# A change to a kernel

A Trainium2 kernel in Tile. Each change is traced through the code before it is run; then its result is given, and at the end why.

## The inputs

From the reference program:

~~~python
D_MODEL = 2048
BATCH = 1
SEQ = 256
DEPTH = 2
GRID_W = 64
CTX_LEN = 256
HEAD_DIM = 128
H_A = 4
WIN_H = 8
WIN_W = 16
H_B = 8
KV_B = 2
H_C = 4
DC = HEAD_DIM // 2
Q_BLOCK = 128
ROPE_THETA = 10000.0
EPS = 1e-6
A_W = H_A * HEAD_DIM
B_QW = H_B * HEAD_DIM
B_KW = KV_B * HEAD_DIM
C_W = H_C * HEAD_DIM
GATE_W = 3 * D_MODEL
SPLITS = (A_W, A_W, A_W, A_W, B_QW, B_KW, B_KW, B_QW, C_W, C_W, C_W, C_W, GATE_W)
N_IN = sum(SPLITS)
kernel_name = "hybrid_natten_gqa_diffattn_prefix_dit"
_drawn_inputs = setup_inputs
def setup_inputs(seed: int = 0) -> dict:
    key = jax.random.key(seed)
    ks = jax.random.split(key, 24)
    f32 = jnp.float32
    sd = D_MODEL ** -0.5
    def nrm(k, shape, s):
        return jax.random.normal(k, shape, f32) * s
    return {
        "x": nrm(ks[0], (BATCH, SEQ, D_MODEL), 1.0),
        "c": nrm(ks[1], (BATCH, D_MODEL), 1.0),
        "ctx": nrm(ks[2], (BATCH, CTX_LEN, D_MODEL), 1.0),
        "c_ctx": nrm(ks[3], (D_MODEL,), 1.0),
        "norm_w": 1.0 + nrm(ks[4], (DEPTH, D_MODEL), 0.02),
        "w_ada": nrm(ks[5], (DEPTH, D_MODEL, 3 * D_MODEL), 0.5 * sd),
        "b_ada": nrm(ks[6], (DEPTH, 3 * D_MODEL), 0.01),
        "w_in": nrm(ks[7], (DEPTH, D_MODEL, N_IN), sd),
        "b_gate": nrm(ks[8], (DEPTH, GATE_W), 0.01),
        "rpb": nrm(ks[9], (DEPTH, H_A, 2 * WIN_H - 1, 2 * WIN_W - 1), 0.02),
        "q_norm_w": 1.0 + nrm(ks[10], (DEPTH, HEAD_DIM), 0.02),
        "k_norm_w": 1.0 + nrm(ks[11], (DEPTH, HEAD_DIM), 0.02),
        "lam_q1": nrm(ks[12], (DEPTH, DC), 0.1),
        "lam_k1": nrm(ks[13], (DEPTH, DC), 0.1),
        "lam_q2": nrm(ks[14], (DEPTH, DC), 0.1),
        "lam_k2": nrm(ks[15], (DEPTH, DC), 0.1),
        "subln_w": 1.0 + nrm(ks[16], (DEPTH, HEAD_DIM), 0.02),
        "w_bo_a": nrm(ks[17], (DEPTH, A_W, D_MODEL), A_W ** -0.5),
        "w_bo_b": nrm(ks[18], (DEPTH, B_QW, D_MODEL), B_QW ** -0.5),
        "w_bo_c": nrm(ks[19], (DEPTH, C_W, D_MODEL), C_W ** -0.5),
        "w_out": nrm(ks[20], (DEPTH, D_MODEL, D_MODEL), sd),
        "final_norm_w": 1.0 + nrm(ks[21], (D_MODEL,), 0.02),
    }
def setup_inputs(seed=0):
    import zlib
    import numpy as np
    out = dict(_drawn_inputs(seed))
    spreads = {}
    factors = {'norm_w': 8.0,
     'b_ada': 8.0,
     'b_gate': 8.0,
     'rpb': 8.0,
     'q_norm_w': 8.0,
     'k_norm_w': 8.0,
     'lam_q1': 7.184,
     'lam_k1': 5.605,
     'lam_q2': 6.353,
     'lam_k2': 8.0,
     'subln_w': 8.0,
     'final_norm_w': 2.763}
    for name, (base, spread) in spreads.items():
        noise = np.random.default_rng([zlib.crc32(name.encode()), seed]).standard_normal(out[name].shape)
        drawn = base * np.exp(spread * noise) if base else spread * noise
        out[name] = __import__('jax').numpy.asarray(drawn.astype(out[name].dtype))
    for name, factor in factors.items():
        out[name] = (out[name] * factor).astype(out[name].dtype)
    return out
~~~

## The kernel

This version passes the check below. Parts that the changes do not touch are left out, as marked.

~~~python
import math
import numpy as np
import concourse.bacc as bacc
import concourse.bass as bass
import concourse.tile as tile
from concourse import mybir
from concourse.bass_utils import run_bass_kernel_spmd
from concourse.masks import make_identity
F32 = mybir.dt.float32
F32R = mybir.dt.float32r
AF = mybir.ActivationFunctionType
ALU = mybir.AluOpType
AX = mybir.AxisListType
P = 128
D = 2048
KT = D // P
T = 512
LAT = 256
DEPTH = 2
EPS = 1e-6
NEG = -1e30
GRID = 64
WIN_W = 16
AQ, AK, AV, AZ = 0, 512, 1024, 1536
BQ, BK, BV, BZ = 2048, 3072, 3328, 3584
CQ, CK, CV, CZ = 4608, 5120, 5632, 6144
GA, GB, GC = 6656, 8704, 10752
# ... lines 28 to 51 left out
JOBS = job_columns()
JOB_INDEX = {key: n for n, key in enumerate(JOBS)}
PARAM_COLS = {}
for _name, _width in (("norm_w", 16), ("b_ada", 48), ("b_gate", 48), ("q_norm", 1), ("k_norm", 1), ("subln", 1), ("final", 16)):
    PARAM_COLS[_name] = (sum(w for _, w in PARAM_COLS.values()), _width)
N_PARAM = sum(w for _, w in PARAM_COLS.values())
# ... lines 58 to 61 left out
    def table(n):
        inv = np.float32(10000.0) ** (-np.arange(n, dtype=np.float32) / np.float32(n))
        ang = np.concatenate([row[:, None] * inv, col[:, None] * inv], axis=-1).astype(np.float32)
        return np.cos(ang).T.astype(np.float32), np.sin(ang).T.astype(np.float32)
# ... lines 66 to 73 left out
def window_mask():
    c = np.arange(GRID)
    start = np.clip(c - WIN_W // 2, 0, GRID - WIN_W)
    inside = (c[None] >= start[:, None]) & (c[None] < start[:, None] + WIN_W)
    m = np.where(inside, 0.0, NEG).astype(np.float32)
    return np.concatenate([m, m])
def pair_sum_selector():
    sel = np.zeros((P, 2), np.float32)
    for j in range(4):
        sel[32 * j, 0] = 1.0
        sel[32 * j + 1, 1] = 1.0
    return sel
class Stream:
    def __init__(self, free):
        self.clock = 0.0
        self.threads = []
        self.free = dict(free)
    def spawn(self, gen, delay=0.0):
        self.threads.append([self.clock + delay, None, gen])
    def ready(self, th):
        return th[1] is None or th[1]()
    def resume(self, th):
        try:
            got = next(th[2])
        except StopIteration:
            self.threads.remove(th)
            return
        delay, cond = got if isinstance(got, tuple) else (got, None)
        th[0], th[1] = self.clock + delay, cond
    def tick(self):
        for th in list(self.threads):
            if th[0] <= self.clock and self.ready(th):
                self.resume(th)
    def force(self, cond):
        while not cond():
            ready = [th for th in self.threads if self.ready(th)]
            assert ready, ("no thread can go on", self.free, [(t[2].__qualname__, t[2].gi_frame.f_lineno) for t in self.threads])
            th = min(ready, key=lambda t: t[0])
            self.clock = max(self.clock, th[0])
            self.resume(th)
    def need(self, **n):
        fits = lambda: all(self.free[k] >= v for k, v in n.items())
        while not fits():
            yield 0.0, fits
        self.take(**n)
    def take(self, **n):
        for k, v in n.items():
            self.free[k] -= v
            assert self.free[k] >= 0, k
    def give(self, **n):
        for k, v in n.items():
            self.free[k] += v
    def main_need(self, **n):
        self.force(lambda: all(self.free[k] >= v for k, v in n.items()))
        self.take(**n)
BUFS = {"v": 6, "qk": 6, "pt": 3, "p": 4, "n": 3, "e": 3}
BANKS = {"acc": 4, "s": 2, "t": 1, "o": 1}
AHEAD = 2
class Trunk:
    def __init__(self, tc, ins, out):
        self.tc, self.nc, self.i, self.out = tc, tc.nc, ins, out
        self.st = Stream({**BUFS, **BANKS, "x": 17, "norm": 1, "heads": 2})
    def open_pools(self, stack):
        tc = self.tc
        self.hp = stack.enter_context(tc.tile_pool(name="h", bufs=16))
        self.xp = stack.enter_context(tc.tile_pool(name="x", bufs=17))
        self.wp = stack.enter_context(tc.tile_pool(name="w", bufs=3))
        self.ap = stack.enter_context(tc.tile_pool(name="a", bufs=6))
        self.cp = stack.enter_context(tc.tile_pool(name="c", bufs=1))
        self.ps = stack.enter_context(tc.tile_pool(name="ps", bufs=1, space=bass.MemoryType.PSUM))
        self.dr = stack.enter_context(tc.tile_pool(name="dr", bufs=1, space=bass.MemoryType.DRAM))
        stack.enter_context(tc.manual_schedule())
    def buf(self, tag, name, shape=(P, T), dtype=F32):
        t = self.ap.tile(list(shape), dtype, tag=tag, bufs=BUFS[tag], name=name)
        return t
    def xt(self, name, dtype=F32):
        t = self.xp.tile([P, T], dtype, tag="x", name=name)
        return t
    def ht(self, name):
        t = self.hp.tile([P, 2, T], F32R, tag="h", name=name)
        return t
    def bank(self, name, tag="acc"):
        t = self.ps.tile([P, T], F32, tag=tag, bufs=BANKS[tag], name=name)
        return t
    def columns(self):
        t = self.ap.tile([P, 2], F32, tag="mz", bufs=6, name="mz")
        return t
    def split(self, hi, lo, src):
        self.nc.scalar.copy(hi, src)
        self.nc.vector.tensor_tensor(out=lo, in0=src, in1=hi.bitcast(F32), op=ALU.subtract)
    def mm(self, out, lhsT, rhs, start, stop):
        self.nc.tensor.matmul(out, lhsT=lhsT, rhs=rhs, start=start, stop=stop)
        n = rhs.shape[-1]
        if rhs.dtype == F32R:
            self.st.clock += max(213, 0.422 * n)
            if n == 256:
                self.st.clock -= 104
        else:
            self.st.clock += max(218, 1.68 * n)
    def mm3(self, out, lh, ll, rh, rl, start, stop):
        self.mm(out, lh, rh, start, False)
        self.mm(out, lh, rl, False, False)
        self.mm(out, ll, rh, False, stop)
    def load_block(self, c):
        c.raw = self.wp.tile(list(c.shape), F32, tag="raw", bufs=3, name="raw")
        self.nc.sync.dma_start(out=c.raw, in_=c.src)
        if c.pre is not None:
            c.pre()
    def split_high(self, c):
        c.wh = self.wp.tile(list(c.shape), F32R, tag="wh", bufs=AHEAD + 1, name="wh")
        self.nc.scalar.copy(c.wh, c.raw)
    def split_low(self, c):
        c.wl = self.wp.tile(list(c.shape), F32R, tag="wl", bufs=AHEAD + 1, name="wl")
        self.nc.vector.tensor_tensor(out=c.wl, in0=c.raw, in1=c.wh.bitcast(F32), op=ALU.subtract)
    def stream(self, blocks):
# ... lines 189 to 191 left out
        def upto(what, count):
            while done[what] < min(count, n):
                c = blocks[done[what]]
                done[what] += 1
                if what == "load":
                    self.load_block(c)
                elif what == "high":
                    upto("load", done[what])
                    self.split_high(c)
                else:
                    upto("high", done[what])
                    self.split_low(c)
        def cut(count):
            upto("low", count)
            upto("load", count + 2)
        self.cut, self.cut_load = cut, lambda count: upto("load", count)
        self.start()
        for at, c in enumerate(blocks):
            upto("low", at + 1)
            for step, _ in enumerate(c.body(c.wh, c.wl)):
                if not c.wave:
                    if step == 1:
                        upto("high", at + AHEAD + 1)
                    elif step == 4:
                        upto("low", at + AHEAD + 1)
                        upto("load", at + AHEAD + 4)
                st.tick()
        st.force(lambda: not st.threads)
    def constants(self):
        nc = self.nc
        c = self.cp
        self.ident = c.tile([P, P], F32, name="ident")
        make_identity(nc, self.ident)
        self.ones = c.tile([P, P], F32, name="ones")
        nc.gpsimd.memset(self.ones, 1.0 / P)
        self.eps = c.tile([P, 1], F32, name="eps")
        nc.gpsimd.memset(self.eps, EPS)
        self.rope = c.tile([P, 4, LAT], F32, name="rope")
        self.mask = c.tile([P, GRID], F32, name="mask")
        self.sel = c.tile([P, 2], F32, name="sel")
        self.par = [c.tile([P, N_PARAM], F32, name=f"par{l}") for l in range(DEPTH)]
        self.one_b = c.tile([P, KT], F32, name="one_b")
        self.g = [c.tile([P, KT, 2], F32, name=f"g{l}") for l in range(DEPTH)]
        self.s = [c.tile([P, KT, 2], F32, name=f"s{l}") for l in range(DEPTH)]
        self.gate = [c.tile([P, KT, 2], F32, name=f"gate{l}") for l in range(DEPTH)]
        self.lam = [c.tile([P, 1], F32, name=f"lam{l}") for l in range(DEPTH)]
        self.part = c.tile([P, 64, 2, 2], F32, name="part")
    def par_col(self, l, name, n=0):
        at, _ = PARAM_COLS[name]
        return self.par[l][:, at + n : at + n + 1]
    def par_cols(self, l, name, a, b):
        at, _ = PARAM_COLS[name]
        return self.par[l][:, at + a : at + b]
    def scale_cols(self, l, name, f):
        cols = self.par_cols(l, name, 0, PARAM_COLS[name][1])
        self.nc.vector.tensor_scalar(out=cols, in0=cols, scalar1=f, scalar2=None, op0=ALU.mult)
    @staticmethod
    def lam_init(l):
        return 0.8 - 0.6 * math.exp(-0.3 * l)
    def late_constants(self):
        nc = self.nc
        nc.sync.dma_start(out=self.rope, in_=self.i["rope"])
        nc.sync.dma_start(out=self.mask, in_=self.i["mask"])
        nc.sync.dma_start(out=self.par[1], in_=self.i["params"][1])
        lvs = []
        for l in range(DEPTH):
            yield 4000.0
            lv = self.buf("p", f"lv{l}", (P, 4, 64))
            lvs.append(lv)
            for j, n in enumerate(("lam_q1", "lam_k1", "lam_q2", "lam_k2")):
                nc.sync.dma_start(out=lv[:, j, :], in_=self.i[n][l : l + 1, :].to_broadcast([P, 64]))
        for l, lv in enumerate(lvs):
            yield 8000.0
            self.scale_cols(l, "b_gate", 0.5)
            self.scale_cols(l, "q_norm", P**-0.5)
            self.scale_cols(l, "k_norm", -0.5)
            self.scale_cols(l, "subln", -0.25 * (1.0 - self.lam_init(l)))
            dots = self.cp.tile([P, 2], F32, name=f"ldot{l}")
            junk = self.buf("n", f"lj{l}", (P, 64))
            for j in range(2):
                nc.vector.scalar_tensor_tensor(out=junk, in0=lv[:, 2 * j, :], scalar=1.0, in1=lv[:, 2 * j + 1, :], op0=ALU.mult, op1=ALU.mult, accum_out=dots[:, j : j + 1])
            yield 3000.0
            ex = self.cp.tile([P, 2], F32, name=f"lexp{l}")
            nc.scalar.activation(ex, dots, AF.Exp)
            yield 3000.0
            nc.vector.tensor_tensor(out=self.lam[l], in0=ex[:, 0:1], in1=ex[:, 1:2], op=ALU.subtract)
            nc.vector.tensor_scalar(out=self.lam[l], in0=self.lam[l], scalar1=self.lam_init(l), scalar2=None, op0=ALU.add)
    def silu(self, out, x, th):
        nc = self.nc
        nc.scalar.activation(th, x, AF.Tanh, scale=0.5)
        nc.vector.tensor_scalar(out=th, in0=th, scalar1=0.5, scalar2=0.5, op0=ALU.mult, op1=ALU.add)
        nc.vector.tensor_tensor(out=out, in0=x, in1=th, op=ALU.mult)
    def silu_rows(self, vecs):
        nc = self.nc
        rows = {}
        for v in vecs:
            for half in range(2):
                r = rows[v, half] = self.buf("v", f"row{v}{half}", (P, 1024))
                nc.sync.dma_start(out=r, in_=self.i[("c_ctx", "c")[v]][0:1, 1024 * half : 1024 * half + 1024].to_broadcast([P, 1024]))
                yield 3000.0
        for r in rows.values():
            th = self.buf("qk", "rowt", (P, 1024))
            nc.scalar.activation(th, r, AF.Tanh, scale=0.5)
            yield 3000.0
            nc.vector.tensor_scalar(out=th, in0=th, scalar1=0.5, scalar2=0.5, op0=ALU.mult, op1=ALU.add)
            nc.vector.tensor_tensor(out=r, in0=r, in1=th, op=ALU.mult)
        return rows
    def ada_load(self, l, f, half):
        w = self.buf("qk", "wad", (P, 1024))
        self.nc.sync.dma_start(out=w, in_=self.i["w_ada_t"][l, f, half])
        return w
    def ada_dot(self, part, w, half, rows, vecs):
        for n, v in enumerate(vecs):
            junk = w if n == len(vecs) - 1 else self.buf("v", "junk", (P, 1024))
            self.nc.vector.scalar_tensor_tensor(out=junk, in0=w, scalar=1.0, in1=rows[v, half], op0=ALU.mult, op1=ALU.mult, accum_out=part[:, v, half : half + 1])
    def inv_rms_act(self, ms, r, u):
        nc = self.nc
        nc.scalar.activation(u, ms, AF.Ln, bias=self.eps)
        nc.scalar.activation(r, u, AF.Exp, scale=-0.5)
        nc.scalar.activation(u, r, AF.Square)
    def inv_rms_newton(self, ms, r, u):
        nc = self.nc
        nc.vector.scalar_tensor_tensor(out=u, in0=ms, scalar=self.eps, in1=u, op0=ALU.add, op1=ALU.mult)
        nc.vector.scalar_tensor_tensor(out=r, in0=u, scalar=-3.0, in1=r, op0=ALU.add, op1=ALU.mult)
    def inv_sqrt_small(self, r, v):
        nc = self.nc
        u = self.ap.tile([P, r.shape[-1]], F32, tag="ru", bufs=2, name="ru")
        I32 = mybir.dt.int32
        nc.vector.tensor_scalar(out=u.bitcast(I32), in0=v.bitcast(I32), scalar1=1, scalar2=None, op0=ALU.logical_shift_right)
        nc.vector.tensor_scalar(out=r.bitcast(I32), in0=u.bitcast(I32), scalar1=-1, scalar2=0x5F3759DF, op0=ALU.mult, op1=ALU.add)
        for _ in range(3):
            nc.vector.scalar_tensor_tensor(out=u, in0=r, scalar=-0.5, in1=r, op0=ALU.mult, op1=ALU.mult)
            nc.vector.tensor_tensor(out=u, in0=u, in1=v, op=ALU.mult)
            nc.vector.scalar_tensor_tensor(out=r, in0=u, scalar=1.5, in1=r, op0=ALU.add, op1=ALU.mult)
    def token_rstd(self, sums, tokens, name):
        return self.token_rows(self.token_columns(sums, tokens), tokens, name)
    def token_columns(self, sums, tokens):
        nc = self.nc
        ms = self.bank("ms", "o")
        for t in tokens:
            self.mm(ms[:, t : t + 1], sums[:, P * t : P * t + P], self.ones[:, 0:1], True, True)
        n = slice(tokens[0], tokens[-1] + 1)
        v = self.ap.tile([P, 4], F32, tag="rv", bufs=2, name="rv")
        r = self.ap.tile([P, 4], F32, tag="rs", bufs=4, name="rs")
        nc.vector.tensor_scalar(out=v[:, n], in0=ms[:, n], scalar1=self.eps, scalar2=None, op0=ALU.add)
        self.inv_sqrt_small(r[:, n], v[:, n])
        return r
    def token_rows(self, r, tokens, name):
        nc = self.nc
        row = self.bank("row", "o")
        for t in tokens:
            self.mm(row[:, P * t : P * t + P], r[:, t : t + 1].to_broadcast([P, P]), self.ident, True, True)
        rstd = self.buf("n", name)
        cs = slice(P * tokens[0], P * tokens[-1] + P)
        nc.scalar.copy(rstd[:, cs], row[:, cs])
        return rstd
    def scale_x(self, kt, rstd):
        x = self.xs[kt]
        self.nc.vector.tensor_tensor(out=x, in0=x, in1=rstd, op=ALU.mult)
    def modulate(self, l, kt):
        nc = self.nc
        x = self.xs[kt]
        h = self.ht(f"h{l}_{kt}")
        hf = self.buf("e", "hf")
        for grp in range(2):
            cs = slice(LAT * grp, LAT * grp + LAT)
            nc.scalar.activation(hf[:, cs], x[:, cs], AF.Identity, bias=self.s[l][:, kt, grp : grp + 1], scale=self.g[l][:, kt, grp : grp + 1])
        nc.scalar.copy(h[:, 0, :], hf)
        self.h[kt], self.hf[kt] = h, hf
    def modulate_low(self, kt):
        h = self.h[kt]
        self.nc.vector.tensor_tensor(out=h[:, 1, :], in0=self.hf[kt], in1=h[:, 0, :].bitcast(F32), op=ALU.subtract)
    def start(self):
        nc = self.nc
        cc = self.buf("e", "cc", (P, KT, 2))
        nc.sync.dma_start(out=cc, in_=self.i["c_cols"])
        self.xs = []
        for kt in range(KT):
            x = self.xt(f"x0_{kt}")
            nc.sync.dma_start(out=x, in_=self.i["x_t"][kt])
            self.xs.append(x)
            if kt == 3:
                nc.sync.dma_start(out=self.sel, in_=self.i["sel"])
                nc.sync.dma_start(out=self.par[0], in_=self.i["params"][0])
        self.sil = self.buf("p", "sil", (P, KT, 32))
        nc.gpsimd.memset(self.sil, 0.0)
        cth = self.buf("e", "cth", (P, KT, 2))
        self.silu(self.sil[:, :, 0:2], cc, cth)
        self.wss = []
        self.mod_at = 0
        for _ in range(4):
            self.load_mod()
        self.cut_load(1)
        for _ in range(4):
            self.load_mod()
        sums = self.buf("n", "sums")
        nc.scalar.activation(sums, self.xs[0], AF.Square, scale=1.0 / math.sqrt(KT))
        for kt in range(1, KT):
            sq = self.buf("e", "sq")
            nc.scalar.activation(sq, self.xs[kt], AF.Square, scale=1.0 / math.sqrt(KT))
            nc.vector.tensor_tensor(out=sums, in0=sums, in1=sq, op=ALU.add)
        nc.vector.tensor_scalar(out=self.one_b, in0=self.par_cols(0, "b_ada", KT, 2 * KT), scalar1=1.0, scalar2=None, op0=ALU.add)
        for q in range(2):
            self.ada_rows(0, q)
        r = self.token_columns(sums, range(4))
        for q in range(2, 4):
            self.ada_rows(0, q)
        self.rstd = self.token_rows(r, range(4), "rstd0")
        self.ada_cols(0)
        self.scale_x(0, self.rstd)
        self.modulate(0, 0)
        for q in range(4):
            self.ada_rows(1, q)
        self.scale_x(1, self.rstd)
        self.modulate_low(0)
    def load_mod(self):
        if self.mod_at < 4 * KT:
            kt, q = divmod(self.mod_at, 4)
            w = self.buf("qk" if self.mod_at % 2 else "v", "wss", (P, 4, 2 * P))
            self.nc.sync.dma_start(out=w, in_=self.i["w_mod"][kt, q])
            self.wss.append(w)
            self.mod_at += 1
    def ada_rows(self, kt, q):
        if kt >= KT:
            return
        if q == 0:
            self.rows = self.bank(f"ada{kt}", "t")
        w = self.wss.pop(0)
        for j in range(4):
            self.mm(self.rows[32 * j : 32 * j + 32, : 2 * P], self.sil[:, 4 * q + j, :], w[:, j, :], q == 0, q == 3)
        if q == 3:
            self.rowsb = self.buf("p", "rowsb", (P, 2 * P))
            self.nc.scalar.copy(self.rowsb, self.rows[:, : 2 * P])
    def ada_cols(self, kt):
        nc = self.nc
        col = self.bank(f"adac{kt}", "t")
        for j in range(2):
            self.mm(col[:, 2 * j : 2 * j + 2], self.rowsb[:, P * j : P * j + P], self.sel, True, True)
        nc.vector.tensor_scalar(out=self.g[0][:, kt, :], in0=col[:, 0:2], scalar1=self.one_b[:, kt : kt + 1], scalar2=self.par_col(0, "norm_w", kt), op0=ALU.add, op1=ALU.mult)
        nc.vector.tensor_scalar(out=self.s[0][:, kt, :], in0=col[:, 2:4], scalar1=self.par_col(0, "b_ada", kt), scalar2=None, op0=ALU.add)
    def wave_blocks(self, l):
        src = self.i["w_first"][l]
        st = self.st
        qs = slice(0, T) if l == 0 else slice(LAT, T)
        every = slice(0, T)
        def rows(kt, j, wh, wl):
            h, first, last = self.h[kt], kt == 0, kt == KT - 1
            cs = qs if j == 4 else every
            c = slice(512 + P * (j - 4), 512 + P * (j - 3))
            self.mm3(self.wave[j][:, cs], wh[:, c], wl[:, c], h[:, 0, cs], h[:, 1, cs], first, last)
        def values(kt, tt, wh, wl):
            h, first, last = self.h[kt], kt == 0, kt == KT - 1
            t = slice(P * tt, P * tt + P)
            self.mm3(self.wave[tt], h[:, 0, t], h[:, 1, t], wh[:, 0:512], wl[:, 0:512], first, last)
        def between(kt, step):
            if l == 0:
                if step == 1 and kt + 1 < KT:
                    self.ada_cols(kt + 1)
                    self.modulate(0, kt + 1)
                elif step == 2:
                    if kt + 1 < KT:
                        self.modulate_low(kt + 1)
                    if kt + 2 < KT:
                        self.scale_x(kt + 2, self.rstd)
                    self.cut(kt + 3)
                if step >= 3 and kt + 2 < KT:
                    self.ada_rows(kt + 2, step - 3)
                    self.load_mod()
            else:
                if step == 0 and kt + 2 < KT:
                    self.modulate(1, kt + 2)
                elif step == 1 and kt + 3 < KT:
                    self.scale_x(kt + 3, self.rstd)
                elif step == 2 and kt + 2 < KT:
                    self.modulate_low(kt + 2)
                elif step == 3:
                    self.cut(kt + 3)
        def body(kt):
            def go(wh, wl):
                if kt == 0:
                    st.main_need(acc=4, s=2, o=1)
                    self.wave = [self.bank(f"wave{l}_{n}", tag) for n, tag in enumerate(("acc",) * 4 + ("s", "s", "o"))]
                    if l == 0:
                        for _ in range(4):
                            self.load_mod()
                    else:
                        self.modulate(1, 0)
                        self.scale_x(1, self.rstd)
                        self.modulate_low(0)
                        self.modulate(1, 1)
                        self.scale_x(2, self.rstd)
                        self.modulate_low(1)
                if l == 0 and kt == 4:
                    st.spawn(self.late_constants())
                order = [(rows, 4), (rows, 5), (rows, 6)] + [(values, tt) for tt in range(4)]
                if kt == KT - 1:
                    order = order[3:4] + order[:3] + order[4:]
                for step, (what, j) in enumerate(order):
                    what(kt, j, wh, wl)
                    if kt == KT - 1:
                        self.wave_done(l, what is values, j)
                    between(kt, step)
                    yield
            return go
        blocks = [Block(src[kt], (P, 896), body(kt)) for kt in range(KT)]
        for b in blocks:
            b.wave = True
        return blocks
    def wave_done(self, l, is_value, j):
        st = self.st
        acc = self.wave[j]
        if is_value:
            if j == 0:
                st.take(v=4)
                self.vals["A"] = self.new_values(512)
            v = self.vals["A"]
            v["tiles"].append(self.buf("v", "v", (P, 1, 2, T), F32R))
            st.spawn(self.wave_value(acc, v, j))
        elif j == 4:
            st.take(qk=3)
            self.first_q = self.buf("qk", "aq", (P, 2, T), F32R)
            self.evac_split(acc, self.first_q, (0, T) if l == 0 else (LAT, T), P**-0.5)
            st.give(s=1)
        else:
            k = self.buf("qk", "ak", (P, 2, T), F32R)
            self.evac_split(acc, k, (0, T))
            if j == 5:
                st.give(s=1)
                st.take(e=1)
                self.bias[0] = self.bias_tile(l, 0)
                self.start_head(l, "A", 0, [self.first_q], k, qk=2)
            else:
                st.give(o=1)
                self.first_k = k
    def wave_value(self, acc, v, j):
        self.evac_split(acc, self.value_pair(v, j), (0, T))
        self.st.give(acc=1)
        v["done"] = len(v["tiles"]) == 4
        yield 0.0
    def value_pair(self, v, tt):
        per = 512 // v["width"]
        return v["tiles"][tt // per][:, tt % per]
    def job_blocks(self, key, l, cols, src, rhs, done):
        c0, c1 = cols
        box = {}
        def body(half):
            def go(wh, wl):
                if half == 0:
                    self.st.main_need(acc=1)
                    box["acc"] = self.bank(f"{key[0]}{key[1]}_{l}")
                acc = box["acc"]
                for j in range(8):
                    k = 8 * half + j
                    rh, rl = rhs(k)
                    self.mm3(acc[:, c0:c1], wh[:, j, :], wl[:, j, :], rh[:, c0:c1], rl[:, c0:c1], k == 0, k == KT - 1)
                    if k == KT - 1:
                        self.st.spawn(done(acc))
                    yield
            return go
        return [Block(src[half], (P, 8, P), body(half)) for half in range(2)]
    def in_blocks(self, l, key, cols, done):
        return self.job_blocks(key, l, cols, self.i["w_main"][l, JOB_INDEX[key]], lambda k: (self.h[k][:, 0, :], self.h[k][:, 1, :]), done)
    def v_blocks(self, l, src, nchunk, width):
        kk = KT // nchunk
        box = {}
        def body(n):
            def go(wh, wl):
                if n == 0:
                    self.st.main_need(acc=4)
                    box["accs"] = [self.bank(f"v{l}_{tt}") for tt in range(4)]
                for j in range(kk):
                    k = n * kk + j
                    for tt in range(4):
                        t = slice(P * tt, P * tt + P)
                        self.mm3(box["accs"][tt][:, :width], self.h[k][:, 0, t], self.h[k][:, 1, t], wh[:, j, :], wl[:, j, :], k == 0, k == KT - 1)
                        yield
                if n == nchunk - 1:
                    v = self.new_values(width)
                    self.vals["B" if width == 256 else "C"] = v
                    self.st.spawn(self.v_evac(box["accs"], width, v))
            return go
        return [Block(src[n], (P, kk, width), body(n)) for n in range(nchunk)]
    def evac_split(self, acc, dst, cols, scale=1.0):
        nc = self.nc
        c0, c1 = cols
        hi, lo = dst[:, 0, c0:c1], dst[:, 1, c0:c1]
        nc.scalar.activation(hi, acc[:, c0:c1], AF.Copy, scale=scale)
        nc.vector.scalar_tensor_tensor(out=lo, in0=acc[:, c0:c1], scalar=scale, in1=hi.bitcast(F32), op0=ALU.mult, op1=ALU.subtract)
    def new_values(self, width):
        return {"width": width, "tiles": [], "done": False, "heads": 0}
    def value(self, v, tt, part):
        per = 512 // v["width"]
        return v["tiles"][tt // per][:, tt % per, part, :]
    def v_evac(self, accs, width, v):
        per = 512 // width
        for tt in range(4):
            if tt % per == 0:
                yield from self.st.need(v=1)
                t = self.buf("v", "v", (P, per, 2, width), F32R)
                v["tiles"].append(t)
            self.evac_split(accs[tt], self.value_pair(v, tt), (0, width))
            self.st.give(acc=1)
            yield 500.0
        v["done"] = True
    def v_free(self, v):
        v["heads"] += 1
        if v["heads"] == (8 if v["width"] == 256 else 4):
            self.st.give(v=len(v["tiles"]))
    def rotate(self, x, t, table, half):
        nc = self.nc
        co, si = self.rope[:, table, :], self.rope[:, table + 1, :]
        for a in range(0, P, half):
            b = a + half if (a // half) % 2 == 0 else a - half
            nc.vector.tensor_tensor(out=t[b : b + half], in0=x[a : a + half], in1=si[a : a + half], op=ALU.mult)
        nc.vector.tensor_tensor(out=x, in0=x, in1=co, op=ALU.mult)
        nc.vector.tensor_tensor(out=x, in0=x, in1=t, op=ALU.add)
    def a_key(self, l, h, box):
        def done(acc):
            yield from self.st.need(qk=1)
            box["k"] = self.buf("qk", "ak", (P, 2, T), F32R)
            self.evac_split(acc, box["k"], (0, T))
            self.st.give(acc=1)
        return done
    def a_query(self, l, h, box, cols):
        def done(acc):
            yield from self.st.need(qk=1)
            q = self.buf("qk", "aq", (P, 2, T), F32R)
            self.evac_split(acc, q, cols, P**-0.5)
            self.st.give(acc=1)
            yield from self.st.need(e=1)
            self.bias[h] = self.bias_tile(l, h)
            self.start_head(l, "A", h, [q], box.get("k", self.first_k), qk=2)
        return done
# ... lines 625 to 628 left out
        yield from st.need(norm=1)
# ... lines 630 to 632 left out
        yield from st.need(o=1)
# ... lines 634 to 640 left out
        st.give(o=1)
        x = sq
        nc.vector.scalar_tensor_tensor(out=x[:, c0:c1], in0=acc[:, c0:c1], scalar=self.par_col(l, which), in1=r[:, :n], op0=ALU.mult, op1=ALU.mult)
        st.give(acc=1)
        self.rotate(x[:, LAT:T], u[:, :LAT], 0, 64)
        yield from st.need(qk=1)
        dst = self.buf("qk", name, (P, 2, T), F32R)
        self.split(dst[:, 0, c0:c1], dst[:, 1, c0:c1], x[:, c0:c1])
        st.give(norm=1)
        then(dst)
    def b_rope(self, l, acc, cols, then):
        nc, st = self.nc, self.st
        c0, c1 = cols
        yield from st.need(norm=1)
# ... lines 655 to 658 left out
        st.give(acc=1)
        yield 1600.0
        yield from st.need(o=1)
# ... lines 662 to 666 left out
        rs = self.ap.tile([P, 4], F32, tag="rs", bufs=4, name="rs")
        v = self.ap.tile([P, 4], F32, tag="rv", bufs=2, name="rv")
# ... lines 669 to 672 left out
        st.give(o=1)
        yield from st.need(qk=1)
# ... lines 675 to 678 left out
        st.give(norm=1)
        then(dst, rs)
    def c_rope(self, acc, cols, scale, then):
        c0, c1 = cols
        st = self.st
        yield from st.need(norm=1)
        x = self.buf("n", "cx")
        self.nc.scalar.activation(x[:, c0:c1], acc[:, c0:c1], AF.Copy, scale=scale)
        st.give(acc=1)
        yield 1000.0
        t = self.buf("n", "crot")
        self.rotate(x[:, LAT:T], t[:, :LAT], 2, 32)
        yield from then(x)
        st.give(norm=1)
    def c_key(self, box):
        def then(x):
            yield from self.st.need(qk=1)
            k = self.buf("qk", "ck", (P, 2, T), F32R)
            self.nc.scalar.copy(k[:, 0, :], x)
            yield 700.0
            self.nc.vector.tensor_tensor(out=k[:, 1, :], in0=x, in1=k[:, 0, :].bitcast(F32), op=ALU.subtract)
            box["k"] = k
        return lambda acc: self.c_rope(acc, (0, T), 1.0, then)
    def c_query(self, l, h, box, cols):
        c0, c1 = cols
        def then(x):
            yield from self.st.need(qk=2)
            qs = []
            for m in range(2):
                q = self.buf("qk", f"cq{m}", (P, 2, T), F32R)
                z = slice(64 - 64 * m, 128 - 64 * m)
                a = slice(64 * m, 64 * m + 64)
                self.nc.gpsimd.memset(q[z].bitcast(F32), 0.0)
                self.split(q[a, 0, c0:c1], q[a, 1, c0:c1], x[a, c0:c1])
                qs.append(q)
            self.start_head(l, "C", h, qs, box["k"], qk=3)
        return lambda acc: self.c_rope(acc, cols, 0.125, then)
    def bias_tile(self, l, head):
        nc = self.nc
        rpb = self.i["rpb"]
        b = self.buf("e", f"bias{head}", (P, 2, 4, GRID))
        for t in range(2):
            for rr in range(2):
                at = (l * 4 + head) * GRID * 465 + (7 - (2 * t + rr)) * 31 + 15
                nc.sync.dma_start(out=b[64 * rr : 64 * rr + 64, t], in_=bass.AP(rpb.tensor, rpb.offset + at, [[464, GRID], [31, 4], [1, GRID]]))
        return b
    def mask_bias(self, b):
        for t in range(2):
            self.nc.vector.tensor_tensor(out=b[:, t], in0=b[:, t], in1=self.mask[:, None, :].to_broadcast([P, 4, GRID]), op=ALU.add)
    def start_head(self, l, kind, h, q, k, qk, rs=None):
        n = {"A": h, "B": 4 + h, "C": 12 + h}[kind]
        self.st.spawn(self.attend(l, kind, h, n, q, k, self.vals[kind], qk, rs), 4000.0)
    def attend(self, l, kind, h, n, q, k, v, qk, rs):
        nc, st = self.nc, self.st
        yield from st.need(heads=1, x=1)
# ... lines 734 to 745 left out
        st.give(heads=1, qk=qk)
# ... lines 747 to 751 left out
        yield from st.need(pt=2 if nkt == 4 else 1)
# ... lines 753 to 763 left out
        yield from st.need(o=1)
# ... lines 765 to 768 left out
        st.give(pt=2 if nkt == 4 else 1)
# ... lines 770 to 795 left out
        yield from st.need(s=len(q), p=len(q))
# ... lines 797 to 815 left out
        st.give(s=len(q))
# ... lines 817 to 826 left out
        yield from st.need(t=1)
# ... lines 828 to 831 left out
        st.give(p=len(q))
# ... lines 833 to 838 left out
        st.give(t=1)
# ... lines 840 to 843 left out
        def done(acc):
            yield from st.need(e=1)
            th = self.buf("e", "th")
            nc.scalar.activation(th[:, c0:c1], acc[:, c0:c1], AF.Tanh, bias=self.par_col(l, "b_gate", 16 * j + d), scale=0.5)
            yield 1500.0
            nc.sync.dma_start(out=self.spill[l][d, :, j, c0:c1], in_=th[:, c0:c1])
            st.give(acc=1)
            yield 1000.0
            st.give(e=1)
# ... lines 853 to 855 left out
        yield from st.need(v=5, qk=6)
# ... lines 857 to 859 left out
        for at in range(len(halves)):
# ... lines 861 to 867 left out
        st.give(v=5, qk=6)
        finish()
    def both(self, c):
        return c[:, :, None].to_broadcast([P, KT, 2])
    def dots_first(self):
        nc, p = self.nc, self.part
        nc.vector.tensor_tensor(out=p[:, 0:48, :, 0], in0=p[:, 0:48, :, 0], in1=p[:, 0:48, :, 1], op=ALU.add)
        b0, b1 = self.par_cols(0, "b_ada", 0, 48), self.par_cols(1, "b_ada", 0, 48)
        for l, out, n, b, f in ((0, self.gate[0], 0, b0[:, 32:48], 0.5), (1, self.s[1], 16, b1[:, 0:16], None), (1, self.g[1], 32, b1[:, 16:32], 1.0)):
            nc.vector.tensor_tensor(out=out, in0=p[:, n : n + KT, :, 0], in1=self.both(b), op=ALU.add)
            if f is not None:
                nc.vector.tensor_scalar(out=out, in0=out, scalar1=f, scalar2=None, op0=ALU.mult if l == 0 else ALU.add)
        nc.vector.tensor_tensor(out=self.g[1], in0=self.g[1], in1=self.both(self.par_cols(1, "norm_w", 0, KT)), op=ALU.mult)
    def dots_second(self):
        nc, p, gate = self.nc, self.part, self.gate[1][:, :, 1]
        nc.vector.tensor_tensor(out=p[:, 48:64, 1, 0], in0=p[:, 48:64, 1, 0], in1=p[:, 48:64, 1, 1], op=ALU.add)
        nc.vector.tensor_tensor(out=gate, in0=p[:, 48:64, 1, 0], in1=self.par_cols(1, "b_ada", 32, 48), op=ALU.add)
        nc.vector.tensor_scalar(out=gate, in0=gate, scalar1=0.5, scalar2=None, op0=ALU.mult)
# ... lines 886 to 915 left out
        def pre():
            box["th"] = []
            for j in range(3):
                if j != 1:
                    w = self.buf("qk", "thl", (P, 2, T))
                    nc.sync.dma_start(out=w[:, : 2 - j // 2, c0:c1], in_=self.spill[l][d, :, j : j + 2 - j // 2, c0:c1])
                    box["th"] += [w[:, 0, c0:c1], w[:, 1, c0:c1]]
# ... lines 923 to 958 left out
        def pre():
            xo = self.buf("p", "xo")
            if l == 0:
                nc.sync.dma_start(out=xo, in_=self.i["x_t"][d])
            else:
                nc.sync.dma_start(out=xo[:, LAT:T], in_=self.x1[d])
            box["xo"] = xo
# ... lines 966 to 989 left out
        def rhs(k):
            st.force(lambda: self.y[k] is not None)
            return self.y[k][:, 0, :], self.y[k][:, 1, :]
# ... lines 993 to 995 left out
    def reset(self, l):
        self.o, self.og, self.y, self.pair = [None] * 16, [None] * 16, [None] * 16, [None] * 8
# ... lines 998 to 1002 left out
        def filler(kind):
            for _ in range(fill[kind]):
                blocks.extend(self.gate_blocks(l, *gates.pop(0)))
# ... lines 1006 to 1016 left out
        def b_key(g):
            def then(dst):
                keys[g]["k"] = dst
            return lambda acc: self.norm_rope(l, acc, (0, T), "k_norm", "bk", then)
        def b_query(h):
            def then(dst, rs):
                self.start_head(l, "B", h, [dst], keys[h // 4]["k"], 2 if h % 4 == 3 else 1, rs)
            return lambda acc: self.b_rope(l, acc, qcols, then)
# ... lines 1025 to 1053 left out
    def run(self):
        nc = self.nc
        self.constants()
        self.h, self.hf = [None] * KT, [None] * KT
        self.vals, self.bias = {}, {}
        self.x1 = self.dr.tile([KT, P, LAT], F32, name="x1")
        self.spill = [self.dr.tile([KT, P, 3, T], F32, name=f"spill{l}") for l in range(DEPTH)]
        self.stream(self.layer_blocks(0) + self.layer_blocks(1))
        for kt in range(KT):
            x = self.xs[kt][:, LAT:T]
            nc.vector.tensor_tensor(out=x, in0=x, in1=self.rstd[:, LAT:T], op=ALU.mult)
            nc.sync.dma_start(out=self.out[kt], in_=x)
class Block:
    def __init__(self, src, shape, go, pre=None):
        self.src, self.shape, self.go, self.pre, self.first, self.wave = src, shape, go, pre, None, False
    def body(self, wh, wl):
        if self.first is not None:
            self.first()
        yield from self.go(wh, wl)
# ... lines 1073 to 1088 left out
    def tiles(m):
        return np.ascontiguousarray(m.reshape(DEPTH, 2, 8, P, KT, P).transpose(0, 4, 1, 3, 2, 5))
# ... lines 1091 to 1107 left out
def kernel(**inputs):
# ... lines 1109 to 1111 left out
    ins = {n: nc.dram_tensor(n, v.shape, mybir.dt.from_np(v.dtype), kind="ExternalInput").ap() for n, v in arrays.items()}
    out = nc.dram_tensor("out", (KT, P, LAT), F32, kind="ExternalOutput").ap()
# ... lines 1114 to 1121 left out
~~~

## The check

Each version is built for the chip and then run in the instruction-level simulator with its race detector on. The run must end, and the outputs must be finite and agree with the reference within bounds. A version can fail by a data race, a semaphore race, a deadlock, NaN or inf, wrong values, a read of memory that it has not written, or a refusal by the build. The simulator fills memory that was never written with NaN and refuses most reads of bytes that still belong to an earlier tile. Tile gives a tile its slot at its first write; tiles of one tag take their slots in the order in which the code first writes them, while other ready work may be reordered; a deadlock over slots is found when the kernel is built.

## Change 1, to the kernel above

~~~diff
--- before.py
+++ after.py
@@ -396,11 +396,13 @@
         r = self.token_columns(sums, range(4))
         for q in range(2, 4):
             self.ada_rows(0, q)
+        self.cut(1)
+        self.ada_rows(1, 0)
         self.rstd = self.token_rows(r, range(4), "rstd0")
         self.ada_cols(0)
         self.scale_x(0, self.rstd)
         self.modulate(0, 0)
-        for q in range(4):
+        for q in range(1, 4):
             self.ada_rows(1, q)
         self.scale_x(1, self.rstd)
         self.modulate_low(0)
~~~

### Trace

1. The diff, in order. Hunk line one adds `self.cut(1)` after `ada_rows(0, 2..3)`: tags raw, wh and wl, the sync, scalar and vector queues. Line two adds `self.ada_rows(1, 0)` before `token_rows` and `ada_cols(0)`: a new PSUM bank `ada1` of tag `t`, and four matmuls that read `self.sil` and one `wss` tile. Line three shortens the later loop from `range(4)` to `range(1, 4)`, so q = 1, 2, 3 stay after `modulate(0, 0)`.

2. `cut(1)` runs `upto("low", 1)` and then `upto("load", 3)`. Block 0 was already loaded by `cut_load(1)`, so it is split into `wh` slot 1 of 3 and `wl` slot 1 of 3. Blocks 1 and 2 are then loaded into raw slots 2 and 3 of 3. No raw slot is reused. Wave blocks take `pre=None`, so no extra hook runs. The later `upto("low", at + 1)` for at = 0 finds the count at 1 and does nothing. The start of `stream` is partly left out, but `self.cut` is assigned before `self.start()`. This closes.

3. Are the `wss` tiles there? Two loops of four `load_mod` calls load eight, alternating tags `v` and `qk`, four each of six. `ada_rows(0, 0..3)` pops four. `ada_rows(1, 0)` pops the fifth, which is w_mod[1, 0], and the later loop pops 6, 7 and 8. The order of weights against q is unchanged: q = 0 uses `self.sil[:, 0..3, :]`. This closes on `self.wss.pop(0)`.

4. Does `self.rows` or `self.rowsb` point at the wrong tile? `ada_rows(0, 3)` copies ada0 into `rowsb` of tag `p` before `ada_rows(1, 0)` rebinds `self.rows`. `ada_cols(0)` reads `self.rowsb`, which is still the kt = 0 copy, since the new one is made only at q = 3 of kt = 1. The values would be right.

5. Tag `t` now. `BANKS` gives `"t": 1`, one bank. The first writes of the tag before the change were: ada0 (q = 0..3, copy out), adac0 (two matmuls, two vector reads), ada1 (q = 0..3, copy out). Each tile's last access preceded the next tile's first write.

6. After the change the sequence is: ada0 complete; ada1 first written by `ada_rows(1, 0)`; adac0 first written in `ada_cols(0)` by `self.mm(col[:, 2 * j : 2 * j + 2], ...)`; then ada1 written again by q = 1, 2, 3 and read by `self.nc.scalar.copy(self.rowsb, self.rows[:, : 2 * P])`. When ada1 is first written, ada0 is done after its copy, so ada1 gets the bank.

7. Can adac0 get a slot? The only slot belongs to ada1 until its last accessor, the scalar copy at q = 3. That copy needs the matmuls of q = 1, 2 and 3, which the code issues on TensorE after adac0's matmuls. The first adac0 matmul therefore waits for a release that depends on matmuls behind it on the same queue. The Trainium skill, in its page on PSUM, states that MATMULs start and complete in program order; only LDWEIGHTS is pulled ahead. The chip cannot lift the later ones past the blocked one.

8. Could scheduling move q = 1..3 of ada1 ahead of adac0? Those matmuls do not depend on adac0: they read `sil` and loaded `wss` tiles, and the final copy takes a `p` slot, of which there are four (sil, rowsb0, rowsb1 make three). Reordering would open the cycle. But `open_pools` enters `tc.manual_schedule()`, and the kernel counts its slots by hand in code order, so the code order is what should stand. The suspicion stays open only on that point.

9. Other rings. Tag `o`: ms is read by the vector `tensor_scalar` in `token_columns`, before row is written in `token_rows`, so one bank suffices. Tag `n`: sums and rstd0 fit in three. Tag `e`: cc, cth, sq and hf rotate as before. The partial outputs at partitions 32j of ada1 keep `q == 0` as start and `q == 3` as stop, and no other group could enter that bank while it is held.

10. The wave loop is untouched: `ada_cols(kt + 1)` at step 1 and `ada_rows(kt + 2, step - 3)` at steps 3 to 6 never hold two `t` tiles at once. Only the prologue does so now.

11. Weighing: the added loads, splits and operands are sound, and the values would be right. The interleaving of adac0 into ada1's accumulation, with one bank for tag `t`, makes a circular wait under the manual order. The forecast is a deadlock over slots, found at the build.

Verdict before the run: it deadlocks (chance of passing: 5 in 100).

### Result

The version deadlocked.

~~~text
DeadlockException: Deadlock detected!
Tile adac0_271 (needed by I-272, InstMatmult from kernel.py::165) is waiting for a slot of tag 't' of pool 'ps' (bufs=1); all of that tag's slots are held by ada1_259.
Tile raw_344 (needed by I-345, InstDMACopy from kernel.py::179) is waiting for a slot of tag 'raw' (without tag= or offset=, a tile's tag is its name) of pool 'w' (bufs=3); all of that tag's slots are held by raw_255, raw_257, raw_342.
If the tiles on a line above must be live at the same time, raise bufs= for their tag or give some of them another tag.
  line 1116, in kernel: with tile.TileContext(nc) as tc, ExitStack() as stack:
~~~

## Trying a fix

Step 7 found this fault: adac0_271, needed by I-272, waits for the one slot of tag `t`, held by ada1_259 until the copy at q = 3. The raw_344 line is likely downstream. A repair can give adac0 a bank outside `t`; `acc` has four, unused before the wave.

~~~diff
--- before.py
+++ after.py
@@ -427,5 +427,5 @@
     def ada_cols(self, kt):
         nc = self.nc
-        col = self.bank(f"adac{kt}", "t")
+        col = self.bank(f"adac{kt}", "t" if kt else "acc")
         for j in range(2):
             self.mm(col[:, 2 * j : 2 * j + 2], self.rowsb[:, P * j : P * j + P], self.sel, True, True)
~~~

With adac0 in tag `acc`, ada1 may hold `t` through its four parts. PSUM stays at eight banks. The wave's `acc` tiles are first written after both vector reads of adac0, so that slot comes back without a cycle, and later kt values never overlap two `t` tiles. The risk is a second fault on the raw ring, whose loads the change moved earlier; but the splits of blocks 1 and 2 precede the loads of blocks 3 and 4 in `cut(3)`. Chance of passing: 92 in 100.

The patched version passed the check.

The run confirms that a bank of tag `acc` for `adac0` cures the fault for the check, though the patched version was not run on a chip. The change keeps its `self.cut(1)` and the early `self.ada_rows(1, 0)`; what is given up is one `acc` bank in the prologue, until its vector reads. The `raw` ring was left as it was and the build passed, which agrees with the reading of that line as a consequence.

## Why change 1 failed

The rule that decides the case comes from the code and the message: a slot stays with its tile until the tile's last access, so with one slot, the first write of a second tile of the tag waits for the first tile's last access. The wait is circular when that last access itself comes after the waiting write, on the same queue in an order that stands (here the manual order) or through a dependency. Here the copy at q = 3 needs the matmuls of q = 1 to 3, which stand behind the first matmul of `adac0` on TensorE's queue. Before the change, `for q in range(4)` stood whole after `self.ada_cols(0)`, which kept the two tiles of tag `t` apart.

On a chip. The build stops while the instructions are being ordered, so no program exists and nothing reaches a chip.

The trace in hindsight. Step 7 decided it. Steps 5 and 6 supply the single bank and the order of first writes, and both hold.

The doubt left open in step 8, that q = 1 to 3 might be moved ahead, is settled: no such move was made. Step 8 rested on an inference about what `tc.manual_schedule()` does. Step 2 holds too: the `cut(1)` loads reuse no `raw` slot, and the patched version keeps that line. The trace did not foresee the second line of the message, but no second fault stood behind it.

To carry over. When a change moves a tile's first write earlier or its last access later, list every tile of the same tag first written in between, and compare the number live at once with the tag's `bufs`. Where there are more tiles than slots, ask whether the last access that would free a slot is ordered after the write that waits for it: if it is, and the order stands, the build deadlocks; if it is not, the write only waits.
